# A change to a kernel

A Trainium2 kernel in raw Bass. Each change is traced through the code before it is run; then its result is given, and at the end why.

## The inputs

From the reference program:

~~~python
D_MODEL = 1024
BATCH = 1
SEQ = 512
DEPTH = 1
CHUNK = 64
Q_BLOCK = 128
EPS = 1e-6
DN_HEADS = 8
DN_DK = 128
DN_DV = 128
DN_CONV = 4
MLA_HEADS = 8
MLA_NOPE = 128
MLA_ROPE = 64
MLA_DV = 128
MLA_KV_RANK = 256
ROPE_THETA = 10000.0
D_FF = 2816
FFN_CONV = 3
DN_QK = DN_HEADS * DN_DK
DN_V = DN_HEADS * DN_DV
MLA_QD = MLA_HEADS * (MLA_NOPE + MLA_ROPE)
MLA_VD = MLA_HEADS * MLA_DV
IN_SPLITS = (DN_QK, DN_QK, DN_V, DN_V, DN_HEADS, DN_HEADS, MLA_QD, MLA_KV_RANK, MLA_ROPE, D_MODEL, D_MODEL)
D_IN = DN_QK * 2 + DN_V * 2 + DN_HEADS * 2 + MLA_QD + MLA_KV_RANK + MLA_ROPE + 2 * D_MODEL
HEAD_DIM = 64
RWKV_HEADS = 8
RWKV_WIDTH = RWKV_HEADS * HEAD_DIM
ATT_HEADS = 8
ATT_WIDTH = ATT_HEADS * HEAD_DIM
IDX_HEADS = 8
IDX_DIM = 64
DECAY_RANK = 64
AAA_RANK = 64
GATE_RANK = 128
MAX_TOPK = 256
D_FF_2 = ((8 * D_MODEL // 3 + 255) // 256) * 256
NORM_EPS = 1e-6
LNX_EPS = 64e-5
RWKV_COLS = 3 * RWKV_WIDTH + DECAY_RANK + AAA_RANK + GATE_RANK
ATT_COLS = 3 * ATT_WIDTH
def setup_inputs(seed=0):
    out = dict(first_inputs(seed))
    for name, value in second_inputs(seed + 1).items():
        if name != "x":
            out[name + "_2"] = value
    return out
def setup_inputs(seed=0):
    import zlib
    import numpy as np
    out = dict(_drawn_inputs(seed))
    spreads = {}
    factors = {'norm1_w': 7.674,
     'dn_norm_w': 8.0,
     'mla_kv_norm_w': 8.0,
     'mla_w_uk': 2.77,
     'mla_q_norm_w': 8.0,
     'mla_k_norm_w': 8.0,
     'norm2_w': 18.355,
     'ffn_conv_b': 25.565,
     'w_decay_up_2': 70.848,
     'k_k_2': 200.0,
     'k_a_2': 12.707,
     'lnx_g_2': 200.0,
     'lnx_b_2': 200.0,
     'norm1_g_2': 5.786,
     'w0_2': 26.568,
     'r_k_2': 6.86,
     'w_o_att_2': 23.841,
     'norm2_g_2': 64.0}
    for name, (base, spread) in spreads.items():
        noise = np.random.default_rng([zlib.crc32(name.encode()), seed]).standard_normal(out[name].shape)
        drawn = base * np.exp(spread * noise) if base else spread * noise
        out[name] = __import__('jax').numpy.asarray(drawn.astype(out[name].dtype))
    for name, factor in factors.items():
        out[name] = (out[name] * factor).astype(out[name].dtype)
    return out
~~~

## The kernel

This version passes the check below. Parts that the changes do not touch are left out, as marked.

~~~python
from contextlib import ExitStack
from itertools import chain
import numpy as np
import concourse.bass as bass
from concourse import mybir
F32 = mybir.dt.float32
F32R = mybir.dt.float32r
I32 = mybir.dt.int32
ALU = mybir.AluOpType
ACT = mybir.ActivationFunctionType
AX_X = mybir.AxisListType.X
P = 128
# ... lines 13 to 15 left out
NT = S // P
# ... lines 17 to 30 left out
DUE_AT = {("z", 1): (("p5", 2, 1), 0), ("z", 2): ("onorm", 7), ("ai", 1): ("gmean", 0)}
# ... lines 32 to 34 left out
class Jobs:
    def __init__(self):
        self.bank_of, self.use_of, self.last = {}, {}, {}
# ... lines 38 to 40 left out
    def begin(self, key, banks):
# ... lines 42 to 44 left out
        self.bank_of[key], self.use_of[key] = b, self.uses[b]
        self.uses[b] += 1
        self.open.append(key)
    def end(self, key, part):
        if key is None:
            key = self.open.pop()
        elif key in self.open:
            self.open.remove(key)
        self.steps += 1
        self.last[key] = self.steps
        if part is not None:
            self.last[key + (part,)] = self.steps
# ... lines 57 to 63 left out
    def wait_ge(self, *wanted):
        pass
# ... lines 66 to 102 left out
COLS = [("one", 1), ("eps", 1), ("qscale", 1), ("lnx", 1), ("ln1024", 1), ("b_ada", 48), ("norm1", 8), ("conv", 96), ("dn_norm", 1),
# ... lines 104 to 112 left out
STEP_BANKS, OUT_BANKS, SUM_BANKS = (0, 1, 2, 3), (4, 5), (1, 2, 4, 5)
# ... lines 114 to 131 left out
def build(nc, a):
    jobs = Jobs()
    last, panels, panel_release, panel_part = jobs.last, jobs.panels, jobs.release, jobs.part
    def bank(name, i=0):
        return jobs.bank_of[name, i]
    def use(name, i=0):
        return jobs.use_of[name, i]
    with ExitStack() as ctx:
# ... lines 140 to 142 left out
        def sem(name):
            if name not in sems:
                sems[name] = ctx.enter_context(nc.semaphore(name))
            return sems[name]
# ... lines 147 to 183 left out
        def panel_due(n):
            if list(panels)[n] in DUE_AT:
                return last[DUE_AT[list(panels)[n]]]
# ... lines 187 to 191 left out
        def ahead(eng, name, i=0):
            if eng in split_before:
                split_before[eng](last[name, i])
        def filled(eng, name, i=0):
            ahead(eng, name, i)
            eng.wait_ge(pe_done, last[name, i])
        def read(name, i=0):
            return bank_read[bank(name, i)], use(name, i) + 1
        def emptied(eng, name, i=0):
            ahead(eng, name, i)
# ... lines 202 to 303 left out
        def tensor_program(pe, te, counting):
            mm, turn = te.matmul, te.transpose
            def begin(name, i=0, banks=ALL_BANKS):
                if counting:
                    jobs.begin((name, i), banks)
                if use(name, i):
                    pe.wait_ge(bank_read[bank(name, i)], use(name, i))
            def end(ins, job=None, part=None):
                if counting:
                    jobs.end(job, part)
                ins.then_inc(pe_done, 1)
            def done_with(stage, i):
                if counting:
                    n = panels[stage, i]
                    panel_release[n] = jobs.steps
                    panel_part[n] = panel_part[n] or jobs.steps
            def panel(stage, i=0, width=256):
                n = jobs.panel(stage, i)
# ... lines 322 to 327 left out
            def project(stage, src, jobs, ready=None, kt=KD, per=2, i0=0, banks=ALL_BANKS):
                for i in range(i0, i0 + jobs):
# ... lines 330 to 340 left out
            def project_by_k(jobs, src, ready, kt=KD, per=2):
                ws = [panel(stage, i // per, PANEL // kt) for stage, i in jobs]
                for stage, i in jobs:
                    begin(stage, i)
                def weights(j, k):
                    c = slice((jobs[j][1] % per) * P, (jobs[j][1] % per + 1) * P)
                    return [x[:, k, c] for x in ws[j]]
                last_of = [None] * len(jobs)
                for k in range(kt + 1):
                    if k < kt:
                        pe.wait_ge(*ready("high", k))
                        for j, (stage, i) in enumerate(jobs):
                            high_products(pst(stage, i), weights(j, k), src(k), k == 0)
                    if k:
                        pe.wait_ge(*ready("low", k - 1))
                        for j, (stage, i) in enumerate(jobs):
                            last_of[j] = mm(pst(stage, i), weights(j, k - 1)[0], src(k - 1)[1], start=False, stop=(k == kt))
                for (stage, i), ins in zip(jobs, last_of):
# ... lines 359 to 389 left out
            def attention(name, units, score, value, smt, ptt, dense):
                n = len(units)
                for u in range(n + 2):
# ... lines 393 to 399 left out
                    for _ in range(DENSE_STEPS[u]):
                        next(dense, None)
# ... lines 402 to 417 left out
            def feed_forward(sfx, norm):
# ... lines 419 to 423 left out
                for p in range(4):
                    jobs = (2 * p, 2 * p + 1)
                    for s in range(3):
# ... lines 427 to 430 left out
                        for m, i in enumerate(jobs):
# ... lines 432 to 439 left out
            def block_1():
# ... lines 441 to 501 left out
                def head_products(what, t, hf, banks):
                    c = slice(t * P, (t + 1) * P)
                    begin((what, t, hf), banks=banks)
                    for h in range(hf * HALF, (hf + 1) * HALF):
                        ins = mm(heads4((what, t, hf))[:, h % HALF, :], tile(K0 + h)[:, c], tile((K0 if what == "kk" else Q0) + h)[:, c],
                                 start=True, stop=True)
                    end(ins)
# ... lines 509 to 528 left out
                for t in range(NT):
# ... lines 530 to 535 left out
                    for hf in range(2):
                        pe.wait_ge(sem("qk_normed"), 4 * hf + 4)
                        head_products("kk", t, hf, ALL_BANKS)
# ... lines 539 to 548 left out
                project("qkv", h_mix, 1, i0=19, banks=(3,))
                for i, b in zip((20, 21), OUT_BANKS):
                    project("qkv", h_mix, 1, i0=i, banks=(b,))
                def join_32_first(t0):
                    if t0 == 0:
                        pe.wait_ge(sem("unit_rows"), 2)
                    for b in range(2):
                        begin(("p5", t0, b), banks=STEP_BANKS)
                    ins = [None, None]
                    for n in range(2 * H):
                        for b in range(2):
                            i, o = slice(64 * b, 64 * b + 32), slice(64 * b + 32, 64 * b + 64)
                            ins[b] = mm(pst(("p5", t0, b))[o, 32 * n:32 * n + 32], inverse_blocks(t0)[i, n, o], unit_rows(t0, 2 * H)[i, n, :],
                                        start=True, stop=True)
                    for b in range(2):
                        end(ins[b], (("p5", t0, b), 0))
                def join_32_second(t0):
                    for b in range(2):
                        emptied(pe, ("p5", t0, b))
                        emptied(pe, "unit_blocks", b)
                    for b in range(2):
                        begin(("x5", t0, b), banks=STEP_BANKS)
                    ins = [None, None]
                    for n in range(2 * H):
                        c = slice(32 * n, 32 * n + 32)
                        mm(pst(("x5", t0, 0))[32:64, c], unit_columns(t0, 2 * H)[32:64, n, :], first_product(t0, 2 * H)[32:64, n, :], start=True, stop=True)
                        for b in range(2):
                            i, o = slice(64 * b + 32, 64 * b + 64), slice(64 * b, 64 * b + 32)
                            ins[b] = mm(pst(("x5", t0, b))[o, c], first_product(t0, 2 * H)[i, n, :], unit_columns(t0, 2 * H)[i, n, :], start=True, stop=True)
                    for b in range(2):
                        end(ins[b], (("x5", t0, b), 0))
                def join_64_first(t):
                    emptied(pe, ("x5", t // 2 * 2, 0))
                    if t == 0:
                        pe.wait_ge(sem("halves_zeroed"), 1)
                    begin(("p6", t), banks=STEP_BANKS)
                    for h in range(H):
                        ins = mm(pst(("p6", t))[64:P, 64 * h:64 * h + 64], inverse_blocks(t // 2 * 2)[0:64, t % 2 * H + h, 64:P], half_rows(t)[0:64, h, :],
                                 start=True, stop=True)
                    end(ins)
                def join_64_second(t):
                    emptied(pe, ("p6", t))
                    emptied(pe, ("x5", t // 2 * 2, 1))
                    pe.wait_ge(sem("unit_placed"), t // 2 + 1)
                    begin(("xt6", t), banks=STEP_BANKS)
                    for h in range(H):
                        ins = mm(pst(("xt6", t))[0:64, 64 * h:64 * h + 64], half_rows(t)[64:P, h, :], inverse_blocks(t // 2 * 2)[64:P, t % 2 * H + h, 64:P],
                                 start=True, stop=True)
                    end(ins)
# ... lines 598 to 603 stand in the diff
                join_32_second(0)
                dense(3)
                join_64_first(0)
                join_64_first(1)
# ... lines 608 to 622 stand in the diff
                for t in range(NT):
                    c = slice(t * P, (t + 1) * P)
                    for hf in range(2 if t else 0):
                        emptied(pe, ("su", t - 1, hf))
                        begin(("ks", t, hf), banks=STEP_BANKS)
                        for h in range(hf * HALF, (hf + 1) * HALF):
                            ins = mm(heads4(("ks", t, hf))[:, h % HALF, :], tile(K0 + h)[:, c], spare(ST + hf)[:, h % HALF, :], start=True, stop=True)
                        end(ins)
                    for hf in range(2 if t == 0 else 0):
                        head_turns("kt", t, hf, STEP_BANKS)
                    if t == 0:
                        join_64_first(2)
                        join_64_first(3)
                    for hf in range(2 if t else 0):
                        pe.wait_ge(sem("gdn_qe"), 2 * t + hf - 1)
                        begin(("ot", t, hf), banks=OUT_BANKS)
                        for h in range(hf * HALF, (hf + 1) * HALF):
                            ins = mm(heads4(("ot", t, hf))[:, h % HALF, :], spare(ST + hf)[:, h % HALF, :], tile(Q0 + h)[:, c],
                                     start=(h % HALF == 0), stop=False)
                        end(ins, (("oq", t, hf), 0))
                    for hf in range(2 if 0 < t < NT - 1 else 0):
                        head_turns("kt", t, hf, STEP_BANKS)
                    emptied(pe, ("xt6", t))
                    for hf in range(2):
                        emptied(pe, ("vt", t, hf))
                        begin(("vn", t, hf), banks=STEP_BANKS)
                        for h in range(HALF):
                            ins = mm(heads4(("vn", t, hf))[:, h, :], pair(AX + 2 * t, hf)[:, h, :], spare(RHS + hf)[:, h, :], start=True, stop=True)
                        end(ins)
                    if t == 0:
                        join_64_second(2)
                        join_64_second(3)
                    for hf in range(2 if t < NT - 1 else 0):
                        head_turns("vt", t + 1, hf, DENSE_BANKS)
                    for hf in range(2 if t < NT - 1 else 0):
                        emptied(pe, ("vn", t, hf))
                        emptied(pe, ("kt", t, hf))
                        begin(("su", t, hf), banks=STEP_BANKS)
                        for h in range(HALF):
                            ins = mm(heads4(("su", t, hf))[:, h, :], spare(KD_ROW + hf)[:, h, :], spare(VN + hf)[:, h, :], start=True, stop=True)
                        end(ins)
                    for hf in range(2):
                        emptied(pe, ("vn", t, hf))
                        emptied(pe, ("kq", t, hf))
                        if t == 0:
                            begin(("ot", t, hf), banks=OUT_BANKS)
                        for h in range(HALF):
                            ins = mm(heads4(("ot", t, hf))[:, h, :], spare(VN + hf)[:, h, :], pair(ATT + 2 * t, hf)[:, h, :],
                                     start=(t == 0), stop=(t == 0 or h == HALF - 1))
# ... lines 672 to 765 left out
            def block_2():
# ... lines 767 to 815 left out
                if counting:
                    jobs.turns[ALL_BANKS] += 1
                    jobs.turns[CHAIN_BANKS] += 1
# ... lines 819 to 1001 left out
                    column_sums("gvar", p, [tile(36 + p)], [(sem("gn_sq"), p + 1)], sel="same64")
                project("ai", h_mix, 2)
                project("ai", h_mix, 1, i0=4)
                project("ai", h_mix, 2, i0=2)
                narrow_turn("wi", ("ai", 4), tile(39), 8)
                project("aq", h_mix, 2)
                for i in range(24):
                    qt, h = i // 8 + 1, i % 8
                    if qt == 1:
                        pe.wait_ge(sem("index_roped"), h // 2 + 2)
                    begin("index", i)
                    end(mm(pst("index", i)[:, 0:(qt + 1) * P], head64(tile(QI + h // 2), h)[:, qt * P:(qt + 1) * P],
                           head64(tile(KI), h)[:, 0:(qt + 1) * P], start=True, stop=True))
                project("aq", h_mix, 6, i0=2)
                for s in range(2):
                    w = panel("av", s)
                    for t in range(NT):
                        if s == 0:
                            begin("av", t)
                        for k in range(KD):
                            ins = product(pst("av", t)[:, 256 * s:256 * s + 256], tokens(h_mix(k), t), [x[:, k, :] for x in w], k == 0, k == KD - 1)
                        end(ins, ("av", t), s)
                    done_with("av", s)
                project("gate_a", h_mix, 8)
                project("yr", parts_in(Y_HIGH, range(RHO, RHO + 4)), 8, lambda k: part_ready("low", "y_rw", k), kt=4, per=4)
                pe.wait_ge(sem("dsa_qk"), 8)
                emptied(pe, "av", 3)
                def score(outs, p, qt):
                    q, ins = slice(qt * P, (qt + 1) * P), [None, None]
                    for c in halves(qt):
                        for j in range(2):
                            ins[j] = mm(outs[j][:, c], head64(tile(AQ + p), j)[:, q], head64(tile(AK + p), j)[:, c], start=True, stop=True)
                    return ins
                def value(out, p, qt, turned):
                    for kt in range(qt + 1):
                        for j in range(2):
                            h = 2 * p + j
                            ins = mm(head64(out, j)[:, 0:P], tile(AV + kt)[:, h * 64:(h + 1) * 64],
                                     turned[j][:, kt * P:(kt + 1) * P], start=(kt == 0), stop=(kt == qt))
                    return ins
                attention("dsa", UNITS, score, value, (30, 31, 32, 29), (33, 34), woven("gate_b", h_mix, 8))
                project("ya", parts_in(OA_HIGH, range(OA, OA + 4)), 8, lambda k: part_ready("low", "o_dsa", k), kt=4, per=4)
                merged = parts_in(MERGE_HIGH, MERGE_LOW)
                project_by_k([("wout", 0), ("wout", 1)], merged, lambda part, k: part_ready(part, "merged", k))
                project("wout", merged, 6, i0=2)
                feed_forward("_2", "rms4")
                column_sums("rms5", 0, [tile(i) for i in (42, 48, 49)],
                            [norm_step("added", "rms5"), norm_step("squares", "rms5", 6), norm_step("squares", "rms5", 7)])
            block_1()
            block_2()
        counted = Counting()
        tensor_program(counted, counted, True)
        block = ctx.enter_context(nc.Block())
        @block.sync
        def _(sp):
            sp.dma_start(cols[:], a["cols"]).then_inc(cols_in, 16)
            sp.dma_start(cT[:], a["cT"]).then_inc(cols_in, 16)
            def load_ada(i):
                sp.dma_start(ar[:, ADA_BASE[i]:ADA_BASE[i] + 8, :], a["ada"][i]).then_inc(ada_in[i], 16)
            def load_panel(stage, i, n):
                if n >= SLOTS:
                    sp.wait_ge(pe_done, panel_release[n - SLOTS])
                dst, src = raw[:, n % SLOTS, :], a["panels"][PANEL_AT[stage] + i]
                if (stage, i) in NARROW_PART:
                    name, w = NARROW_PART[stage, i]
                    dst, src = (x.rearrange("p (k c) -> p k c", k=KD) for x in (dst, src))
                    sp.dma_start(dst[:, :, 0:w], a[name]).then_inc(panel_in[n % SLOTS], 16)
                    dst, src = dst[:, :, w:], src[:, :, w:]
                sp.dma_start(dst, src).then_inc(panel_in[n % SLOTS], 16)
            def swap_rows(dst, src, n, done):
                for q in range(4):
                    here, there = slice(32 * q, 32 * q + 32), slice(32 * (q ^ 1), 32 * (q ^ 1) + 32)
                    sp.dma_start(ar[there, dst:dst + n, :], ar[here, src:src + n, :]).then_inc(sem(done), 16)
            sp.dma_start(xT[:], a["xT"]).then_inc(x_in, 16)
            load_ada(0)
            load_panel("qkv", QKV_ORDER[0] // 2, 0)
            load_ada(2)
            load_panel("qkv", QKV_ORDER[2] // 2, 1)
            load_ada(1)
            load_ada(3)
            sp.dma_start(cm[:], a["cm"]).then_inc(consts_in, 16)
            ada_after = {("mkv", 0): 7, ("mq", 0): 8, ("mq", 2): 9, ("mq", 3): 11}
            for (stage, i), n in panels.items():
                if n >= 2:
                    load_panel(stage, i, n)
                if (stage, i) == ("z", 2):
                    for hf in range(2):
                        filled(sp, ("ot", NT - 1, hf))
                    sp.dma_start(wide[:], a["wide"]).then_inc(sem("wide_in"), 16)
                    sp.dma_start(trig[:, 0, :].bitcast(I32), a["posb"]).then_inc(pos_in, 16)
                    load_ada(4)
                    load_ada(5)
                    load_ada(6)
                if (stage, i) in ada_after:
                    sp.wait_ge(sem("ada_used"), ada_after[stage, i] - 5)
                    load_ada(ada_after[stage, i])
                if (stage, i) == ("mq", 2):
                    sp.wait_ge(sem("ada_used"), 5)
                    load_ada(10)
                if (stage, i) == ("ukv", 1):
                    sp.wait_ge(sem("kr_w"), 1)
                    swap_rows(KRW_SWAP, KRW, 1, "krw_swapped")
                if (stage, i) == ("gate_dn0", 0):
                    for j in range(8, 12):
# ... lines 1106 to 1124 left out
                if (stage, i) == ("wo", 0):
                    sp.wait_ge(pe_done, last["gate_mla1", 3])
# ... lines 1127 to 1131 left out
                if (stage, i) == ("rkv", 3):
                    sp.wait_ge(pe_done, last["rms3", 0])
# ... lines 1134 to 1137 left out
                if (stage, i) == ("wout", 0):
                    for j in range(KD // 2):
                        sp.wait_ge(sem(f"x_kept{j}"), 16)
                    sp.wait_ge(pe_done, last["gate_b", 7])
# ... lines 1142 to 1150 left out
        def _(act):
# ... lines 1152 to 1164 left out
            def high_input(name, shift=None, part=(0, KD), stage=None):
                for i in range(*part):
                    if stage and i == (3 if stage[0] == "wag" else 2):
                        ahead(act, *stage)
# ... lines 1169 to 1194 left out
            def rstd(job, i, tmp, out, scale, done, value, bias="eps", power_bias=0.0):
                if job[:3] == "rms":
                    act.wait_ge(pe_done, last[job, i])
# ... lines 1198 to 1203 left out
            def rstds(job, jobs, tiles, scale, done, used=None, bias="eps", power_bias=0.0):
                for i in jobs:
# ... lines 1206 to 1210 left out
                for i in jobs:
                    out = tile(tiles[i % len(tiles)])
                    link(af(out, out, ACT.Exp, bias=power_bias, scale=-0.5), done, i + 1)
            def attention(name, units, scale, smt, ptt, out, before, between):
                n = len(units)
                for u in range(n + 2):
                    before(u)
                    if u < n:
                        p, qt = units[u]
                        w = (qt + 1) * P
                        ahead(act, (name, "scores", 2 * u + 1))
# ... lines 1222 to 1264 left out
            def block_1():
# ... lines 1266 to 1283 left out
                def conv_silu(n):
# ... lines 1285 to 1287 left out
                    if n in SPLIT_AFTER:
                        ahead(act, "qkv", QKV_ORDER[n + 1])
                def conv_tap(n):
                    i = QKV_ORDER[n]
                    filled(act, "qkv", i)
                    link(nc.scalar.mul(tile(Q0 + i), pst("qkv", i), col("conv", 4 * i + 3)), sem("conv_tap"), n - 10)
                def unit_rstds(g):
                    logarithm_next()
                    rstds("l2", range(4 * g, 4 * g + 4), (28, 29, 30, 31), 1.0, sem("l2_rstd"), sem("qk_normed"),
# ... lines 1297 to 1310 left out
                rstds("l2", range(4, 8), (28, 29, 30, 31), 1.0, sem("l2_rstd"), sem("qk_normed"))
                conv_silu(9)
                conv_silu(10)
                logarithm_next()
                for t in range(NT):
                    ahead(act, ("kk", t, 1))
                    for hf in range(2):
                        n = 2 * t + hf + 1
                        act.wait_ge(sem("gb_masked"), n)
                        link(af(pair(ATT + 2 * t, hf), pair(ATT + 2 * t, hf), ACT.Exp), sem("gdn_decay"), n)
                        link(af(spare(2 * t + hf), heads4(("gb", t, hf)), ACT.Exp), *read(("gb", t, hf)))
                    conv_tap(11 + t)
                    if t:
                        act.wait_ge(sem("ax_made"), t)
                        gather(AX, SQUARES[0], t - 1, "ax_gathered")
                act.wait_ge(sem("ax_made"), NT)
                gather(AX, SQUARES[0], NT - 1, "ax_gathered")
                act.wait_ge(sem("gc_dve"), 1)
                link(af(sm4[:, EGC, :, :], sm4[:, GC, :, :], ACT.Exp))
                link(af(sm4[:, KDEC, :, 0:8], sm4[:, KDEC, :, 0:8], ACT.Exp), sem("gc_act"), 1)
                conv_tap(15)
                for n in range(11, 15):
                    conv_silu(n)
                conv_tap(16)
                conv_silu(15)
                unit_rstds(2)
                conv_silu(16)
                conv_tap(17)
                conv_silu(17)
                conv_tap(18)
                unit_rstds(3)
                conv_silu(18)
                def first_product_kept(t0):
                    for b in range(2):
                        o = slice(64 * b + 32, 64 * b + 64)
                        filled(act, ("p5", t0, b))
                        link(nc.scalar.copy(first_product(t0, 2 * H)[o], pst(("p5", t0, b))[o, :].rearrange("p (n c) -> p n c", c=32)), *read(("p5", t0, b)))
                def second_product_kept(t):
                    filled(act, ("p6", t))
                    link(nc.scalar.copy(tile(HALVES + t)[64:P, :], pst(("p6", t))[64:P, :]), *read(("p6", t)))
                conv_tap(19)
                act.wait_ge(sem("qk_normed"), 16)
                act.wait_ge(sem("unit_rows"), 2)
                for b in range(2):
                    o = slice(32 * b, 32 * b + 32)
                    link(nc.scalar.copy(half_rows(0, NT * H)[o, :, o], all_rows()[o]))
                first_product_kept(0)
                conv_tap(20)
                conv_silu(19)
                conv_tap(21)
                second_product_kept(0)
                second_product_kept(1)
# ... lines 1363 to 1373 stand in the diff
                        second_product_kept(3)
                        act.wait_ge(sem("gdn_qe"), 4)
                    for hf in range(2):
                        filled(act, ("vn", t, hf))
                        link(nc.scalar.copy(spare(VN + hf), heads4(("vn", t, hf))), *read(("vn", t, hf)))
                    for hf in range(2):
                        filled(act, ("ot", t, hf))
                        link(nc.scalar.copy(ar[:, V0 + hf * HALF:V0 + (hf + 1) * HALF, t * P:(t + 1) * P],
                                            heads4(("ot", t, hf))), *read(("ot", t, hf)))
                logarithm_next()
                for g in range(2):
                    rstds("onorm", range(4 * g, 4 * g + 4), (28, 29, 30, 31), 1.0 / P, sem("o_rstd"), sem("o_scaled"))
                for h in range(H):
                    filled(act, "z", h)
                    link(af(tile(Q0 + h), pst("z", h), ACT.Silu), *read("z", h))
                act.wait_ge(sem("ada_used"), 1)
                for i in range(2):
                    filled(act, "mkv", i)
                    link(nc.scalar.copy(tile(CKV + i), pst("mkv", i)), *read("mkv", i))
                for i in range(2):
                    link(af(tile(12 + i), tile(CKV + i), ACT.Square), sem("kv_sq"), i + 1)
                for i in range(12):
                    filled(act, "mq", i)
                    if i == 0:
                        act.wait_ge(sem("o_scaled"), 8)
                    if i == 8:
                        act.wait_ge(sem("ada_used"), 8)
                    if i < H:
                        link(nc.scalar.copy(tile(QN + i), pst("mq", i)), *read("mq", i))
                    else:
                        link(af(tile(QR_SQUARE[i - H]), pst("mq", i), ACT.Square), sem("qr_sq"), i - H + 1)
                        link(nc.scalar.mul(tile(QN + i), pst("mq", i), col("qn_rope")), *read("mq", i))
                    if i == 11:
                        act.wait_ge(sem("angle"), 2)
                        for k in range(2):
                            link(af(trig[:, k, :], tile(42 - k), ACT.Sin), sem("trig"), k + 1)
                    if i == 3:
                        logarithm_next()
                        rstd("kvn", 0, tile(14), tile(15), 1.0 / RANK, sem("kv_rstd"), 1)
                        for k in range(2):
                            act.wait_ge(sem("ckv"), k + 1)
                            high(tileR(CKV_HIGH[k]), tile(CKV + k), *part_ready("high", "ckv", k))
                act.wait_ge(sem("kr_w"), 1)
                link(af(krope[:], krope[:], ACT.Square), sem("kr_sq"), 1)
                filled(act, "qss")
                link(nc.scalar.copy(tile(MV + 7)[0:H, :], pst("qss")[0:H, :]), *read("qss"))
                for h in range(H):
                    filled(act, "uk", h)
                    link(nc.scalar.copy(tile(KN + h), pst("uk", h)), *read("uk", h))
# ... lines 1423 to 1461 left out
                for i in range(KD):
                    if i >= 4:
                        ahead(act, "y_mla1", i - 4)
# ... lines 1465 to 1472 left out
            def block_2():
# ... lines 1474 to 1478 left out
                for i in range(KD - 2):
                    ahead(act, "down", i)
                    square(i)
                split(last["down", KD - 1, 0])
                act.wait_ge(pe_done, last["down", KD - 1, 0])
                for i in range(KD - 2):
                    weighted_high(i)
                split(last["down", KD - 2, 1])
                ahead(act, "down", KD - 2)
# ... lines 1488 to 1509 left out
                def copied(dst, key):
                    filled(act, key)
                    link(nc.scalar.copy(dst, pst(key).rearrange("p (k c) -> p k c", c=P) if len(dst.shape) == 3 else pst(key)), *read(key))
# ... lines 1513 to 1529 left out
                for p in range(4):
                    act.wait_ge(pe_done, last["kkn", p])
                    link(af(pst("kkn", p), pst("kkn", p), ACT.Ln, bias=st[:, 60:61], scale=float(2 ** 20)))
                    link(af(pst("kkn", p), pst("kkn", p), ACT.Exp, scale=-0.5, bias=col("ln1024")), sem("kk_rstd"), p + 1)
                def tap(j):
                    i = RKV_ORDER[j]
                    job, n = ("rkv", i) if i < 12 else ("gd", 1)
                    act.wait_ge(pe_done, last[job, n])
# ... lines 1538 to 1543 left out
                ahead(act, ("rm", 0, 0))
# ... lines 1545 to 1548 left out
                ahead(act, "rkv", 8)
# ... lines 1550 to 1554 left out
                ahead(act, "rkv", 9)
# ... lines 1556 to 1673 left out
                for m in range(8):
                    ahead(act, "ya", m)
# ... lines 1676 to 1685 left out
                ahead(act, "wout", 7)
                rstd("rms4", 0, tile(8), tile(RMS4_RSTD), 1.0 / D, *norm_step("rstd", "rms4"))
                for p in range(11):
                    for j in range(2):
                        i, job = 2 * p + j, 4 * p + j
                        ahead(act, "up_2", job)
# ... lines 1692 to 1704 left out
        def _(dve):
# ... lines 1706 to 1802 left out
            def gated_up(sfx, conv):
                for p in range(11):
                    for j in range(2):
# ... lines 1806 to 1809 left out
                        conv(job, i, tile(i % 4))
# ... lines 1811 to 1821 left out
            def block_1():
# ... lines 1823 to 1851 left out
                def unit_heads(g):
                    for n in range(4 * g, 4 * g + 4):
                        i = QKV_ORDER[n]
                        dve.wait_ge(sem("l2_rstd"), n + 1)
                        link(tt(tile(Q0 + i), tile(Q0 + i), tile(28 + n % 4), ALU.mult), sem("qk_normed"), n + 1)
                def conv(n):
                    i = QKV_ORDER[n]
                    filled(dve, "qkv", i)
                    causal_conv("qkv", i, tile(Q0 + i), [col("conv", 4 * i + j) for j in range(4)], None, None,
                                tapped=(sem("conv_tap"), n - 10) if n >= 11 else None)
                for n in range(8):
                    conv(n)
                unit_heads(0)
                conv(8)
# ... lines 1866 to 1874 left out
                conv(9)
                filled(dve, "gc")
                link(v.tensor_copy(sm4[:, GC, :, :], pst("gc")[:, 0:64].rearrange("p (t c) -> p t c", c=16)), *read("gc"))
                link(tt(sm4[:, GCB, :, 0:8], sm4[:, GC, :, 0:8], sm4[:, AB_X, :, 8:16], ALU.add))
                link(tt(sm4[:, KDEC, :, 0:8], sm4[:, GC, :, 8:16], sm4[:, GCB, :, 0:8], ALU.subtract), sem("gc_dve"), 1)
                unit_heads(1)
                conv(10)
                for t in range(NT):
                    for hf in range(2):
                        filled(dve, ("gb", t, hf))
                        for h in range(HALF):
                            ins = stt(pair(ATT + 2 * t, hf)[:, h, :], heads4(("gb", t, hf))[:, h, :], tok(GCB, t, hf * HALF + h, 1),
                                      const("neg_after"), ALU.subtract, ALU.add)
                            if h < HALF - 1:
                                link(ins)
                        link(ins, sem("gb_masked"), 2 * t + hf + 1)
                    for hf in range(2):
                        dve.wait_ge(sem("gdn_decay"), 2 * t + hf + 1)
                        filled(dve, ("kk", t, hf))
                        link(tt(pair(AX + 2 * t, hf), heads4(("kk", t, hf)), pair(ATT + 2 * t, hf), ALU.mult), *read(("kk", t, hf)))
                    tell(sem("ax_made"), t + 1)
                    conv(11 + t)
                units = unit_inverses(21, 23, SQUARES, "unit_blocks", "ax_gathered", UNIT_ROWS)
                steps(units, 1)
                conv(15)
                steps(units, 8)
                conv(16)
                steps(units, 7)
                conv(17)
                steps(units, 7)
                conv(18)
                steps(units, 9)
                conv(19)
                def negated(dst, src, s=None, value=None):
                    link(ts(dst, src, -1.0, None, ALU.mult), s, value)
                def joined_32(t0):
                    for b in range(2):
                        filled(dve, ("x5", t0, b))
                    low, upper = (pst(("x5", t0, b)).rearrange("p (n c) -> p n c", c=32) for b in range(2))
                    negated(half_rows(t0, 2 * H)[32:64, :, 0:32], low[32:64])
                    negated(inverse_blocks(t0)[64:96, :, 96:P], upper[64:96], *read(("x5", t0, 1)))
                    negated(inverse_blocks(t0)[0:32, :, 32:64], low[0:32], *read(("x5", t0, 0)))
                def joined_64(t):
                    filled(dve, ("xt6", t))
                    negated(inverse_blocks(t // 2 * 2)[0:64, t % 2 * H:t % 2 * H + H, 64:P],
                            pst(("xt6", t))[0:64, :].rearrange("p (h c) -> p h c", c=64), *read(("xt6", t)))
                def attend(t):
                    for hf in range(2):
                        filled(dve, ("kq", t, hf))
# ... lines 1924 to 1936 stand in the diff
                for t in range(NT):
                    for hf in range(2):
                        h0 = hf * HALF
                        if t:
                            filled(dve, ("ks", t, hf))
                            link(tt(spare(RHS + hf), heads4(("ks", t, hf)), bh(tok(EGC, t, h0, 4)), ALU.mult), *read(("ks", t, hf)))
                            link(tt(spare(RHS + hf), heads4(("vt", t, hf)), spare(RHS + hf), ALU.subtract), *read(("vt", t, hf)))
                        else:
                            filled(dve, ("vt", t, hf))
                            link(v.tensor_copy(spare(RHS + hf), heads4(("vt", t, hf))), *read(("vt", t, hf)))
                    for hf in range(2 if t < NT - 1 else 0):
                        h0 = hf * HALF
                        filled(dve, ("kt", t, hf))
                        link(tt(spare(KD_ROW + hf), heads4(("kt", t, hf)), bh(tok(KDEC, t, h0, 4)), ALU.mult), *read(("kt", t, hf)))
                        if t:
                            filled(dve, ("oq", t, hf))
                            link(tt(spare(ST + hf), spare(ST + hf), bh(tok(EGC, t, 8 + h0, 4)), ALU.mult))
                    if t == 0:
                        joined_64(2)
                        joined_64(3)
                    if t == 0:
                        dve.wait_ge(sem("gdn_qe"), 6)
                    for hf in range(2 if t < NT - 1 else 0):
                        filled(dve, ("su", t, hf))
                        if t:
                            link(tt(spare(ST + hf), spare(ST + hf), heads4(("su", t, hf)), ALU.add), *read(("su", t, hf)))
                        else:
                            link(v.tensor_copy(spare(ST + hf), heads4(("su", t, hf))), *read(("su", t, hf)))
                for h in range(H):
                    dve.wait_ge(sem("o_rstd"), h + 1)
                    link(stt(tile(V0 + h), tile(V0 + h), col("dn_norm"), tile(28 + h % 4), ALU.mult, ALU.mult), sem("o_scaled"), h + 1)
                ada_products(4)
                ada_products(5)
                ada_products(6)
                for h in range(H):
                    emptied(dve, "z", h)
                    link(tt(tile(V0 + h), tile(V0 + h), tile(Q0 + h), ALU.mult), sem("o_dn"), h + 1)
                ada_out(4)
                ada_out(5)
                ada_products(7)
                ada_out(6)
                ada_products(8)
                ada_out(7)
                ada_products(9)
                ada_out(8)
                ada_products(10)
                dve.wait_ge(sem("kv_rstd"), 1)
                for k in range(2):
                    link(stt(tile(CKV + k), tile(CKV + k), col("kv_norm", k), tile(15), ALU.mult, ALU.mult), sem("ckv"), k + 1)
# ... lines 1986 to 2064 left out
                def conv(job, i, dst):
                    causal_conv("up", job, dst, [col("fconv", 3 * i + j) for j in range(3)], None, None, bias=col("fbias", i))
                filled(dve, "rms2")
                gated_up("", conv)
# ... lines 2069 to 2083 left out
            def block_2():
# ... lines 2085 to 2113 left out
                for p in range(4):
                    ahead(dve, "kkn", p)
# ... lines 2116 to 2304 left out
        def _(pool):
# ... lines 2306 to 2324 left out
            def add_squares(name, base, stage=None):
                for i in range(1, KD - 2):
                    if stage:
                        ahead(pool, stage, i)
# ... lines 2329 to 2334 left out
            def low_gated(sfx):
                for i in range(NF):
                    ahead(pool, "up" + sfx, 43 if i >= NG else 4 * (i // 2) + 2 + i % 2)
# ... lines 2338 to 2343 left out
            def block_1():
# ... lines 2345 to 2348 left out
                for n in range(16):
                    ahead(pool, "qkv", QKV_ORDER[n])
                    if n == 11:
                        ahead(pool, ("kk", 1, 1))
                        ahead(pool, ("kk", 3, 1))
                    pool.wait_ge(sem("conv_silu"), n + 1)
                    if n >= 4:
                        pool.wait_ge(pe_done, last["l2", n - 4])
                    x = tile(Q0 + QKV_ORDER[n])
                    link(tt(tile(24 + n % 4), x, x, ALU.mult), sem("l2_sq"), n + 1)
                    if n in SPLIT_AFTER[:-2]:
                        ahead(pool, "qkv", QKV_ORDER[n + 1])
                ahead(pool, "l2", 11)
                for n in range(8, 16):
                    if n == 12:
                        ahead(pool, "qkv", QKV_ORDER[18])
                    pool.wait_ge(sem("l2_rstd"), n + 1)
                    x = tile(Q0 + QKV_ORDER[n])
                    link(tt(x, x, tile(28 + n % 4), ALU.mult), sem("qk_normed"), n + 1)
# ... lines 2368 to 2376 left out
                def decayed_queries(t):
                    for hf in range(2):
                        filled(pool, ("kq", t, hf))
# ... lines 2380 to 2385 left out
                ahead(pool, "qkv", QKV_ORDER[19])
# ... lines 2387 to 2395 left out
                for i in range(2 * H):
                    if i == 0:
                        ahead(pool, "z", 7)
# ... lines 2399 to 2401 left out
                    else:
                        if i in (H, H + 4):
                            ahead(pool, "uk", 0 if i == H else 7)
# ... lines 2405 to 2407 left out
                    if i == H + 2:
                        pool.wait_ge(pe_done, last["qss", 0])
                    if i >= H + 4:
                        pool.wait_ge(pe_done, last["kss", i - H - 4])
# ... lines 2412 to 2417 left out
            for p in range(4):
                ahead(pool, "aup", p)
                pool.wait_ge(sem("key_factor"), p + 1)
                ahead(pool, "rkv", 4 + p)
# ... lines 2422 to 2426 left out
            ahead(pool, ("rm", 0, 0))
# ... lines 2428 to 2438 left out
            for t in range(NT):
                ahead(pool, ("rw_p5", t - 2, 1) if t >= 2 else "gup", 0 if t >= 2 else 3)
# ... lines 2441 to 2451 left out
            split(last["rms5", 0])
# ... lines 2453 to 2492 left out
def lay_out(i):
    f = {k: np.asarray(v) for k, v in i.items()}
# ... lines 2495 to 2503 left out
    c["conv"] = f["dn_conv_w"][0].reshape(4, 24, P).transpose(2, 1, 0).reshape(P, 96)
# ... lines 2505 to 2530 left out
def kernel(**inputs):
# ... lines 2532 to 2535 left out
    aps = {n: nc.dram_tensor(n + "_dram", x.shape, mybir.dt.from_np(x.dtype), kind="ExternalInput").ap() for n, x in arrays.items()}
    aps["out"] = nc.dram_tensor("out_dram", (P, KD, S), F32, kind="ExternalOutput").ap()
    build(nc, aps)
    r = run_bass_kernel_spmd(nc, [{n + "_dram": x for n, x in arrays.items()}], core_ids=[0])
    y = r.results[0]["out_dram"]
    return np.ascontiguousarray(y.transpose(1, 0, 2).reshape(D, S).T).reshape(1, S, D)
~~~

## The check

Each version is built for the chip and then run in the instruction-level simulator with its race detector on. The run must end, and the outputs must be finite and agree with the reference within bounds. A version can fail by a data race, a semaphore race, a deadlock, NaN or inf, wrong values, a read of memory that it has not written, or a refusal by the build. The simulator fills memory that was never written with NaN and refuses most reads of bytes that still belong to an earlier tile.

## Change 1, to the kernel above

~~~diff
--- before.py
+++ after.py
@@ -598,6 +598,9 @@
                 def dense(n):
                     for _ in range(n):
                         next(values, None)
+                def query_products(t):
+                    for hf in range(2):
+                        head_products("kq", t, hf, OUT_BANKS)
                 values = woven("qkv", h_mix, 2, 22)
                 join_32_first(0)
                 dense(3)
@@ -608,15 +611,17 @@
                 dense(2)
                 join_64_second(0)
                 join_64_second(1)
-                dense(8)
+                dense(2)
                 pe.wait_ge(sem("qk_normed"), 16)
-                for t in range(NT):
-                    for hf in range(2):
-                        head_products("kq", t, hf, OUT_BANKS)
-                    if t == 1:
-                        join_32_first(2)
-                    if t == 3:
-                        join_32_second(2)
+                query_products(0)
+                dense(2)
+                query_products(1)
+                dense(2)
+                query_products(2)
+                join_32_first(2)
+                dense(2)
+                query_products(3)
+                join_32_second(2)
                 for hf in range(2):
                     pe.wait_ge(sem("conv_silu"), 20 + 4 * hf)
                     head_turns("vt", 0, hf, DENSE_BANKS)
@@ -1363,11 +1368,11 @@
                 conv_silu(20)
                 conv_tap(22)
                 conv_silu(21)
+                ahead(act, ("p5", 2, 1))
+                first_product_kept(2)
                 conv_silu(22)
                 conv_tap(23)
-                ahead(act, ("p5", 2, 1))
                 conv_silu(23)
-                first_product_kept(2)
                 for t in range(NT):
                     if t == 0:
                         second_product_kept(2)
@@ -1924,13 +1929,15 @@
                         link(tt(pair(ATT + 2 * t, hf), heads4(("kq", t, hf)), pair(ATT + 2 * t, hf), ALU.mult), *read(("kq", t, hf)))
                 joined_32(0)
                 conv(20)
+                conv(21)
                 joined_64(0)
                 joined_64(1)
-                conv(21)
+                attend(0)
+                attend(1)
                 conv(22)
+                attend(2)
+                attend(3)
                 conv(23)
-                for t in range(NT):
-                    attend(t)
                 joined_32(2)
                 dve.wait_ge(sem("gc_act"), 1)
                 dve.wait_ge(sem("gdn_qe"), 2)
~~~

### Trace

1. The hunks, in diff order.
   - PE, lines 598 on: adds `query_products(t)`, which calls `head_products("kq", t, hf, OUT_BANKS)` on banks 4 and 5.
   - PE, lines 608 on: `dense(8)` becomes four `dense(2)`, three of them between the kq groups. `join_32_first(2)` moves from after kq 1 to after kq 2. `join_32_second(2)` stays after kq 3.
   - ACT: `ahead(act, ("p5", 2, 1))` and `first_product_kept(2)` move ahead of `conv_silu(22)`, `conv_tap(23)` and `conv_silu(23)`.
   - DVE: `conv(21)` moves ahead of `joined_64(0)`. `attend(0)` and `attend(1)` come before `conv(22)`; `attend(2)` and `attend(3)` come before `conv(23)`.

2. Dense count. The old calls are 3 + 3 + 2 + 8 = 16. The new ones are 3 + 3 + 2 + 2 + 2 + 2 + 2 = 16. `woven("qkv", h_mix, 2, 22)` makes two jobs, and 16 calls match eight k steps each. Job 22 fills the first eight. Job 23 starts in the `dense(2)` before `sem("qk_normed")` and ends in the last `dense(2)`, between `join_32_first(2)` and kq 3. The generator's body is left out, but it receives the same number of `next` calls.

3. Does an open job 23 confuse the bookkeeping? `jobs.end(None)` runs `self.open.pop()`. With qkv 23 open, `head_products` begins a kq key and `end(ins)` pops that one, the newest. `join_32_first` passes `(("p5", t0, b), 0)`, and `elif key in self.open` removes exactly those. When dense resumes, only qkv 23 remains of this stretch. Step numbers come from the counting pass, so every wait built on `last[...]` moves with the new order.

4. Banks. STEP_BANKS users keep their order: p5 0, x5 0, p6 0 and 1, xt6 0 and 1, p5 2, x5 2. OUT_BANKS users keep theirs: qkv 20, qkv 21, then kq 0 to 3. The value of DENSE_BANKS is left out. The recurrence loop holds `vt` of t+1 in it while `ot` of t still occupies 4 and 5 and `su` takes a STEP bank, so it can hardly share those banks. The Trainium skill's PSUM page says the first matmul of a group clears the has_written bits of its own bank only. The kq groups on 4 and 5 therefore leave qkv 23's partial sum alone, provided it sits in a dense bank. Job 22 was already open in this way around the join products.

5. Do the kq groups find free banks? kq(0,0) needs qkv 20 read and kq(0,1) needs qkv 21 read. DVE runs `conv(20)` and `conv(21)` first. `conv(21)` waits for `conv_tap` from ACT, and ACT does `conv_tap(20)`, `conv_silu(19)`, `conv_tap(21)` before `second_product_kept(0)`. `conv_silu(19)` needs only DVE `conv(19)`, which is already issued. No loop arises there. kq 1 needs `attend(0)`, kq 2 needs `attend(1)` and kq 3 needs `attend(2)`.

6. DVE through the new order: `joined_32(0)`, conv 20, conv 21, `joined_64(0)`, `joined_64(1)`, attend 0, attend 1, conv 22, attend 2, attend 3, conv 23, `joined_32(2)`.
   - xt6 0 and 1 need p6 emptied by ACT, which reaches `second_product_kept` after `conv_tap(21)`. It is free to run.
   - attend 0 needs kq 0, and kq 0 needs `qk_normed` at 16. That comes from pool and `unit_rstds(3)`, with no dependence on conv 20 or later.
   - conv 22 needs `conv_tap(22)`. ACT issues it after `conv_silu(20)`, ahead of the moved lines.
   - attend 2 needs kq 2, which needs only attend 1.
   - attend 3 needs kq 3, behind qkv 23 and attend 2.
   - conv 23 needs `conv_tap(23)`.

7. ACT in the new order: `conv_silu(21)`, `first_product_kept(2)`, `conv_silu(22)`, `conv_tap(23)`, `conv_silu(23)`. The product waits for p5 2, which PE issues after kq 2. kq 2 needs attend 1, and attend 1 needs nothing ACT has still to do. p5 2 takes banks 0 and 1, if the choice rotates, and these are freed by `second_product_kept(0)` and `(1)`, already issued. `conv_silu(22)` needs DVE conv 22, which follows attend 1. `conv_tap(23)` needs the last dense pair, right after p5 2. So conv 23 on DVE, after attend 3, gets its tap. The chain closes without a cycle.

8. Does `join_32_second(2)` stall? It needs p5 2 emptied by `first_product_kept(2)`, now issued earlier. It needs xt6 0 and 1 read by `joined_64`. Both hold. The following `sem("conv_silu")` waits of 20 and 24 are met by `conv_silu(19)` and `conv_silu(23)`, neither of which waits on a later PE job.

9. Weight splitting is the hidden side. `DUE_AT` ties panel ("z", 1) to `(("p5", 2, 1), 0)`. That step used to follow qkv 23 and now precedes it. Could the split of z 1 overwrite the weights qkv 23 still reads? The splitter and the number of split buffers are left out. ("z", 2) is due at onorm 7. ACT handles the onorm values before it reads any z job, which points to that step lying before panel z 0 is released. So either a third buffer exists or the release is waited for separately. In both cases z 1 does not land on the live qkv panel. The evidence is indirect.

10. Could that split hang? If it waits for qkv 23's release, ACT stalls in `ahead` before `first_product_kept(2)`. PE reaches the end of qkv 23 with kq 2 and p5 2 issued, needing attend 1 and no further ACT work. DVE's `filled` on kq 3, if it splits too, also waits only for that. The raw load on the sync queue waits on a PE step of the same kind. This ends in progress.

11. Memory. `attend` writes the ATT pair in place from its own kq bank. The exponentials there were ordered by `gdn_decay`, which DVE already waited for, so running before conv 22 changes no writer. `first_product(2, ...)` is still written only after p5 2 completes, hence after `qk_normed` 16, so the l2 scratch tiles are finished. V tiles 22 and 23 keep their writer order. Pool's `decayed_queries` still waits for its kq job.

12. Semaphores. Each bank's read count is raised in use order, because the next `begin` waits for the previous reader. `conv_tap` and `conv_silu` still rise in index order from ACT alone. No wait gains a second way to be met.

13. Weighing. No certain fault appears. The riskiest new access is the split of panel z 1 while qkv 23 is half done. What speaks for it is the z 2 due point, not a printed wait. The bank and order chains close with `last[...]`, `attend(1)` before `conv(22)`, and `first_product_kept(2)` before `conv_silu(22)`. The forecast is a pass.

Verdict before the run: it passes the check (chance of passing: 85 in 100).

### Result

The version passed the check. It also gave the right result on a Trainium2 chip.

## Why change 1 passed

A near version deadlocked:

~~~text
DeadlockException: Deadlock detected!
simulate(): machine quiescent with 35 timeline(s) still parked — deadlock:
  core 0 I-11189: parked on SemWait { wait: SyncWait { sync_type: semaphore, id: 100, ant_name: Some("pe_done"), wait_mode: sem_ge_imm, wait_value: Some(77), wait_reg: None }, receive_overhead_ns: 8 }
  core 0 I-1429: parked on SemWait { wait: SyncWait { sync_type: semaphore, id: 106, ant_name: Some("bank5_read"), wait_mode: sem_ge_imm, wait_value: Some(9), wait_reg: None }, receive_overhead_ns: 29 }
[cut]
~~~

From that version to this one:

~~~diff
--- before.py
+++ after.py
@@ -609,14 +609,16 @@
                 join_64_first(0)
                 join_64_first(1)
+                dense(2)
+                join_64_second(0)
+                join_64_second(1)
+                dense(2)
                 pe.wait_ge(sem("qk_normed"), 16)
                 query_products(0)
                 dense(2)
-                join_64_second(0)
-                join_64_second(1)
                 query_products(1)
-                dense(4)
+                dense(2)
                 query_products(2)
                 join_32_first(2)
-                dense(4)
+                dense(2)
                 query_products(3)
                 join_32_second(2)
@@ -1055,5 +1057,4 @@
         counted = Counting()
         tensor_program(counted, counted, True)
-        print(sorted(((v,k) for k,v in jobs.last.items()),key=lambda x:x[0])[60:140])
         block = ctx.enter_context(nc.Block())
         @block.sync
@@ -1929,9 +1930,9 @@
                 joined_32(0)
                 conv(20)
-                attend(0)
+                conv(21)
                 joined_64(0)
                 joined_64(1)
+                attend(0)
                 attend(1)
-                conv(21)
                 conv(22)
                 attend(2)
~~~

The tightest place is the first kq pair. `for i, b in zip((20, 21), OUT_BANKS)` puts qkv 20 in bank 4 and qkv 21 in bank 5. `query_products(0)` takes the same two banks, and `begin` makes the tensor queue wait on `bank_read[bank(name, i)]`. Bank 5 becomes free only when DVE's `conv(21)` has read it. This version issues `conv(21)` before `attend(0)`, so both kq groups of tile 0 can start.

The near version had `attend(0)` right after `conv(20)`, with `conv(21)` behind `attend(1)`. `attend(0)` loops over both halves and waits with `filled(dve, ("kq", t, hf))`. The second kq group waits for bank 5, bank 5 waits for `conv(21)`, and `conv(21)` stands behind `attend(0)` on DVE's in-order queue.

The message shows a wait for `bank5_read` at 9 and one for `pe_done` at 77. Likely these are the tensor queue at the second kq group and ACT at `conv_tap(22)`, which waits for qkv 22. The message names no engines, and the earlier bank uses are left out. The rule comes from the code: a bank's next `begin` waits for its last reader, and that reader must not queue behind a consumer of the new contents.

The trace in hindsight. The forecast was right. Step 5 decided it: kq(0,1) "needs qkv 21 read", and DVE runs `conv(20)` and `conv(21)` first. That is the edge the near version closed into a cycle. Recounted: the dense calls total 16 before and after, and the waits for 20 and 24 match `conv_silu(19)` and `conv_silu(23)`. Step 2 assumed one `next` per k step, step 4 guessed at DENSE_BANKS, step 7 made its banks conditional on rotation, and steps 9 and 10 inferred the splitter; those lines are left out. The passed check and the correct chip result settle that no hang or wrong value arose from the earlier due point of panel z 1, but not which guard orders it. Step 13 ranked that split above the bank 5 handover, the place where the near version failed.

To carry over. When consumers are moved earlier on an in-order queue, list the previous occupant of each PSUM bank their producer needs. Check that the read freeing that bank is issued before the consumer, not behind it on the same queue.
